# A change to a kernel

A Trainium2 kernel in Tile. Each change is traced through the code before it is run; then its result is given, and at the end why.

## The inputs

From the reference program:

~~~python
D_MODEL = 1024
BATCH = 1
SEQ = 1024
DEPTH = 1
HEAD_DIM = 64
ROPE_THETA = 10000.0
EPS = 1e-6
ATTN_SCALE = HEAD_DIM ** -0.5
Q_BLOCK = 128
DSA_HEADS = 8
DSA_Q_RANK = 256
DSA_KV_RANK = 128
IDX_HEADS = 8
IDX_DIM = 64
IDX_SCALE = IDX_HEADS ** -0.5 * IDX_DIM ** -0.5
DSA_TOPK_MAX = 256
NSA_HEADS = 8
NSA_KV_HEADS = 2
NSA_GROUP = NSA_HEADS // NSA_KV_HEADS
CMP_BLOCK = 32
CMP_STRIDE = 16
SLC_BLOCK = 64
SLC_COUNT = 16
WINDOW = 512
FORCE_BONUS = 1e4
MIX_WIDTH = DSA_HEADS * HEAD_DIM + NSA_HEADS * HEAD_DIM
IN_SIZES = (DSA_Q_RANK, DSA_KV_RANK, IDX_DIM, IDX_HEADS,
            NSA_HEADS * HEAD_DIM, 3 * 2 * NSA_KV_HEADS * HEAD_DIM, NSA_HEADS * 3)
IN_WIDTH = sum(IN_SIZES)
MEM_LEN = 256
XATTN_HEADS = 4
XATTN_HEAD_DIM = 128
D_FF = 4 * D_MODEL
kernel_name = "hybrid_dsa_nsa_memory_block"
~~~

The reference program's inputs, by name, type and shape:

~~~text
x: float32 [1, 1024, 1024]
mem: float32 [1, 256, 1024]
norm1_g: float32 [1, 1024]
w_in: float32 [1, 1024, 1760]
dsa_cq_g: float32 [1, 256]
dsa_ckv_g: float32 [1, 128]
w_dsa_uq: float32 [1, 256, 512]
w_dsa_ukv: float32 [1, 128, 128]
w_idx_q: float32 [1, 256, 512]
idx_k_ln_g: float32 [1, 64]
idx_k_ln_b: float32 [1, 64]
dsa_qn_g: float32 [1, 64]
dsa_kn_g: float32 [1, 64]
nsa_cmp_pe: float32 [1, 2, 32, 64]
w_nsa_cmp: float32 [1, 2, 32, 64, 64]
nsa_qn_g: float32 [1, 64]
nsa_kn_g: float32 [1, 3, 64]
w_out: float32 [1, 1024, 1024]
norm2_g: float32 [1, 1024]
mem_norm_g: float32 [1, 1024]
w_xq: float32 [1, 1024, 512]
w_xk: float32 [1, 1024, 512]
w_xv: float32 [1, 1024, 512]
xq_norm_g: float32 [1, 128]
xk_norm_g: float32 [1, 128]
w_xo: float32 [1, 512, 1024]
norm3_g: float32 [1, 1024]
w_ff_in: float32 [1, 1024, 4096]
w_ff_out: float32 [1, 4096, 1024]
~~~

## The kernel

This version passes the check below. Parts that the changes do not touch are left out, as marked.

~~~python
import math
from contextlib import ExitStack
import numpy as np
import concourse.bass as bass
import concourse.tile as tile
from concourse import mybir
F32 = mybir.dt.float32
F32R = mybir.dt.float32r
BF16 = mybir.dt.bfloat16
U32 = mybir.dt.uint32
I32 = mybir.dt.int32
I16 = mybir.dt.int16
U16 = mybir.dt.uint16
AF = mybir.ActivationFunctionType
ALU = mybir.AluOpType
AX = mybir.AxisListType
PSUM = bass.MemoryType.PSUM
DRAM = bass.MemoryType.DRAM
P = 128
L = 1024
DM = 1024
NT = L // P
PARTS = ((0, 4), (4, 4))
EPS = 1e-6
BIG = 1e30
TOPK = 256
IDX_SCALE = 8 ** -0.5 * 64 ** -0.5
XSCALE = 128 ** -0.5
NCMP = 63
KG = 2
NS = 4
G = 2
RINGS = {
    "p1": {"x4": 5, "st": 2, "relu": 4, "wraw": 4, "whi": 6, "wlo": 6, "c8": 4, "c4": 2, "kraw": 5, "pc": 2},
    "p2": {"x4": 5, "st": 1, "relu": 2, "whi": 4, "wlo": 4, "c8": 3, "c4": 1, "kraw": 4, "pc": 2},
    "dn": {"b4": 4, "h": 8, "relu": 2, "wraw": 2, "whi": 4, "wlo": 4},
    "res": {"b4": 4, "g": 2},
    "d2": {"b4": 2, "h": 8, "relu": 2, "whi": 4, "wlo": 4},
    "d3": {"h": 16, "relu": 2, "wraw": 4, "whi": 10, "wlo": 10},
}
PSUMS = {"p1": {"D": 4, "M": 3, "C": 1}, "main": {"S": 2, "PT": 2, "PV": 1, "D": 2, "M": 1}}
TAGS = {"p1": ("D", "M", "C"), "p2": ("D", "M", "D"), "dn": ("D", "M"), "d2": ("S", "PT"), "d3": ("D", "M")}
PLAN_HEAD = ("ag", "av")
PLAN_MAIN = ("ag",)
PLAN_TAIL = ("ag", "av")
SLC, WIN, DSA, IDX = 0, 2, 4, 5
_INS = ["x", "mem", "norm1_g", "w_in", "dsa_cq_g", "dsa_ckv_g", "w_dsa_uq", "w_dsa_ukv", "w_idx_q", "idx_k_ln_g",
# ... lines 48 to 73 left out
TC_ARGS = {"schedule_with_timeline_sim": True}
PACES = (1.35, 1.35, 1.35, 1.75, 1.75)
REST = 70.0
def drain(gen):
    for _ in gen:
        pass
# ... lines 80 to 93 left out
def merge(a, b):
    drain(beside(*a, *b))
def together(att, fill, projected):
    da = df = lead = 0.0
    tile_, need, part, pace = -1, -2, 0, PACES[0]
# ... lines 99 to 120 left out
def chain(*gens):
    for x in gens:
        yield from x
def alternate(*streams):
    streams = list(streams)
    i = 0
    while streams:
        i %= len(streams)
        w = next(streams[i], None)
        if w is None:
            streams.pop(i)
        else:
            i += 1
            yield w
def take(gen, amount):
    done = 0.0
    while done < amount:
        w = next(gen, None)
        if w is None:
            return
        done += w
        yield w
def build(nc, tc, I, C, out):
    v, s, g, te = nc.vector, nc.scalar, nc.gpsimd, nc.tensor
    ctx = ExitStack()
    W = {n: I[n][0] for n in I}
    cst = ctx.enter_context(tc.tile_pool(name="cst", bufs=1))
    dr = ctx.enter_context(tc.tile_pool(name="dr", bufs=1, space=DRAM))
    psum = {"pool": None, "n": None}
    at_pool = tc.tile_pool(name="at", bufs=1, side="right", reuse_waits="tile")
    at = at_pool.__enter__()
    sp_pool = tc.tile_pool(name="sp", bufs=1, side="right", reuse_waits="tile")
    srow = sp_pool.__enter__()
    p1_pool, p1_psum = tc.tile_pool(name="p1", bufs=1, reuse_waits="tile"), tc.tile_pool(name="ps1", bufs=1, space=PSUM)
    p1 = p1_pool.__enter__()
    psum.update(pool=p1_psum.__enter__(), n=PSUMS["p1"])
    def pst(tag, shape):
        return psum["pool"].tile(shape, F32, tag=tag, name="ps" + tag, bufs=psum["n"][tag],
                                 padded_shape=[P, 512 // int(np.prod(shape[2:]))] + list(shape[2:]))
    def ring(pool, tag, shape, dt=F32):
        n = RINGS[pool.name if isinstance(pool.name, str) else "dn"][tag]
        return pool.tile(shape, dt, tag=tag, name=tag, bufs=n)
    def row(ap):
        return ap[None, :]
    def const(name, shape, pool=cst):
        t = pool.tile(shape, F32, tag=name, name=name)
        nc.sync.dma_start(t, C[name])
        return t
    def const16(name, shape):
        t = at.tile(shape, BF16, tag=name, name=name)
        f = ring(p1, "x4", shape)
        nc.sync.dma_start(f, C[name])
        v.tensor_copy(t, f)
        return t
    def bcast(name, src, w):
        t = cst.tile([P, w], F32, tag=name, name=name)
        nc.sync.dma_start(t, src.to_broadcast([P, w]))
        return t
    def swap(x):
        return halves(x)[..., ::-1, :]
    def halves(x):
        if len(x.shape) == 2:
            return x.rearrange("p (j i) -> p j i", j=2)
        return x.rearrange("p h (j i) -> p h j i", j=2)
    def mm(o, a, b, start, stop):
        te.matmul(o, a, b, start=start, stop=stop)
    def small(pool, tag, w, dt=F32, bufs=2, p=P):
        return pool.tile([p, w], dt, tag=tag, name=tag, bufs=bufs)
    late = {"x": ring(p1, "x4", [P, DM])}
    nc.sync.dma_start(late["x"], I["x"][0, 0:P, :])
    ident = const("c_ident", [P, P])
    mhalf = cst.tile([P, 1], F32, tag="mhalf", name="mhalf")
    v.memset(mhalf, -0.5)
    def rsqrt_of(pool, ss, n, w, tag):
        ms = small(pool, tag + "ms", w)
        v.tensor_scalar(ms, ss, 1.0 / n, EPS, op0=ALU.mult, op1=ALU.add)
        r = small(pool, tag + "r", w)
        g.tensor_tensor(r, ms, mhalf[:, 0:1].to_broadcast([P, w]), op=ALU.pow)
        return r
    def split_ps(src, hi, lo):
        s.activation(hi, src, AF.Copy)
        v.tensor_tensor(lo, src, hi, op=ALU.subtract)
    plan = {"i": 0, "w": PLAN_MAIN}
    def split_w(raw, hi, lo):
        h, l = plan["w"][plan["i"] % len(plan["w"])]
        plan["i"] += 1
        if h == "a":
            s.activation(hi, raw, AF.Copy)
        elif h == "v":
            v.tensor_copy(hi, raw)
        else:
            g.tensor_scalar(hi, raw, 1.0, 1.0, op0=ALU.mult, op1=ALU.mult)
        (v if l == "v" else g).tensor_tensor(lo, raw, hi, op=ALU.subtract)
    def load_w(pool, shape, *srcs):
        raw = ring(pool, "wraw", shape)
        for dst, src in srcs:
            nc.sync.dma_start(dst(raw), src)
        hi, lo = ring(pool, "whi", shape, F32R), ring(pool, "wlo", shape, F32R)
        split_w(raw, hi, lo)
        return hi, lo
    wholes = {"i": 0}
    def load_whole(pool, shape, *srcs):
        wholes["i"] += 1
        raw = ring(pool, ("whi", "wlo")[wholes["i"] % 2], shape)
        for dst, src in srcs:
            nc.sync.dma_start(dst(raw), src)
        return [raw]
    turns = {"i": 0}
    def to_T(pool, x_t, xs, nk, turn=False):
        for c in range(0, nk, 4):
            m = min(4, nk - c)
# ... lines 232 to 241 left out
    def norm_T(pool, x_t, gb, xs):
        ss = small(at, "nss", 1)
        xn = ring(pool, "x4", [P, DM])
        s.activation(xn, x_t, AF.Square, accum_out=ss)
        r = rsqrt_of(at, ss, DM, 1, "n")
        v.scalar_tensor_tensor(xn, x_t, r[:, 0:1], gb, op0=ALU.mult, op1=ALU.mult)
        to_T(pool, xn, xs, DM // P)
    def norm_T2(pool, x_t, gb, xs):
        ss = small(pool, "nss", 1)
        s.activation(xs[0], x_t.rearrange("p (k c) -> p k c", c=P), AF.Square, accum_out=ss)
        r = rsqrt_of(pool, ss, DM, 1, "n")
        for c in range(0, DM, 512):
            xn = ring(pool, "relu", [P, 512])
            v.scalar_tensor_tensor(xn, x_t[:, c:c + 512], r[:, 0:1], gb[c // 512], op0=ALU.mult, op1=ALU.mult)
            to_T(pool, xn, [x[:, c // P:c // P + 4] for x in xs], 4)
    def weights(pool, xs, nk, wsrc, parts):
        w = sum(n for _, n in parts)
        for k0 in range(0, nk, KG):
            kn = min(KG, nk - k0)
            srcs, o = [], 0
            for c0, n in parts:
                srcs.append((lambda r, o=o, n=n: r[:, :, o:o + n],
                             wsrc[k0 * P:(k0 + kn) * P, c0:c0 + n].rearrange("(k p) n -> p k n", p=P)))
                o += n
            ws = load_w(pool, [P, kn, w], *srcs) if len(xs) == 2 else load_whole(pool, [P, kn, w], *srcs)
            for k in range(kn):
                yield [x[:, k, :] for x in ws]
    def gemm(pool, xs, nk, nt, wsrc, chunks, consume, begun=None):
        for ci, parts in enumerate(chunks):
            w = sum(n for _, n in parts)
# ... lines 272 to 285 left out
    def xT(pool, nt, whole=False):
        parts = [pool.tile([P, DM // P, nt * P], F32 if whole else F32R, tag="x" + n, name="x" + n)
                 for n in ("h" if whole else "hl")]
        return (parts, [lambda t, k, x=x: x[:, k, t * P:(t + 1) * P] for x in parts],
                lambda t: [x[:, :, t * P:(t + 1) * P] for x in parts])
    def gain(pool, src, tag="x4"):
        gb = ring(pool, tag, [P, DM])
        nc.sync.dma_start(gb, row(src).to_broadcast([P, DM]))
        return gb
    def gain2(pool, src):
        gs = [ring(pool, "h", [P, 512]) for _ in range(2)]
        for i, gb in enumerate(gs):
            nc.sync.dma_start(gb, row(src[i * 512:(i + 1) * 512]).to_broadcast([P, 512]))
        return gs
    qraw = [[[dr.tile([P, n, 256], F32, tag=f"q{k}{t}{c}", name=f"q{k}{t}{c}") for c in range(2)] for t, n in PARTS]
            for k in range(3)]
    oT_dr = [[dr.tile([P, P], F32, tag=f"o{t}{c}", name=f"o{t}{c}") for c in range(8)] for t in range(NT)]
    KX = [[dr.tile([P, 2, 256], F32R, tag=f"KX{a}{c}", name=f"KX{a}{c}") for c in range(2)] for a in range(2)]
    VX = [[dr.tile([P, 2, 256], F32R, tag=f"VX{a}{c}", name=f"VX{a}{c}") for c in range(2)] for a in range(2)]
    x2_dr = [dr.tile([P, DM], F32, tag=f"x2{t}", name=f"x2{t}") for t in range(NT)]
    ahead = {0: late["x"]}
    def load_x(x_t, t):
        return nc.sync.dma_start(x_t, I["x"][0, t * P:(t + 1) * P, :])
    def norm_ahead(pool):
        gb = gain(pool, W["norm1_g"])
        for t in range(4, 8):
            ss = small(at, "nss", 1)
            s.activation(ring(pool, "x4", [P, DM]), ahead[t], AF.Square, accum_out=ss)
            r = rsqrt_of(at, ss, DM, 1, "n")
            v.scalar_tensor_tensor(ahead[t], ahead[t], r[:, 0:1], gb, op0=ALU.mult, op1=ALU.mult)
            yield 1.0
    def project(pool, part, late, st):
# ... lines 318 to 340 left out
        KT = []
# ... lines 342 to 355 left out
        def stage_q(k, c, t, pt):
            if t == 0:
                qst[:] = [ring(pool, "st", [P, nt, 256])]
            if k != 1 and t % 2 == part:
                v.tensor_copy(qst[0][:, t, :], pt)
            else:
                s.activation(qst[0][:, t, :], pt, AF.Copy)
            if t == nt - 1:
                nc.sync.dma_start(qraw[k][part][c], qst[0])
        def consume(ci, t, pt):
            T = t0 + t
# ... lines 367 to 398 left out
            if ci in (5, 6):
                b = ci - 5
                V = st["V"][b]
                s.activation(kraw[t][:, 2 * b:2 * b + 2, :], pt[:, :128].rearrange("p (a d) -> p a d", d=64), AF.Copy)
                split_ps(pt[:, 128:256].rearrange("p (a d) -> p a d", d=64), V[:, T, :, 0, :], V[:, T, :, 1, :])
        def w_in(chunks, first, begun=None):
            return gemm(pool, xf, DM // P, nt, W["w_in"], chunks,
                        lambda ci, t, pt: consume(ci + first, t, pt), begun)
        def consume_kv(ci, t, pt):
            s.activation(kraw[t][:, DSA, :], pt[:, :64], AF.Copy)
            split_ps(pt[:, 64:128], st["Vd"][:, t0 + t, 0, :], st["Vd"][:, t0 + t, 1, :])
        def k_prep():
            for t in range(nt):
                T = t0 + t
                kr = kraw[t]
                ta = ring(pool, "relu", [P, 6, 64])
                s.activation(ta, kr, AF.Square)
                ss = small(pool, "kss", 6)
                v.tensor_reduce(ss, ta, axis=AX.X, op=ALU.add)
                r = rsqrt_of(pool, ss, 64, 6, "k")
                v.tensor_tensor(kr, kr, r[:, :, None].to_broadcast([P, 6, 64]), op=ALU.mult)
                g.tensor_tensor(kr, kr, kg[:, 0:6, :], op=ALU.mult)
                g.tensor_tensor(kr[:, IDX, :], kr[:, IDX, :], lnb, op=ALU.add)
                tb = ring(pool, "relu", [P, 6, 64])
                g.tensor_tensor(halves(ta), halves(kr), cos[:, T, None, None, :].to_broadcast([P, 6, 2, 32]), op=ALU.mult)
                v.tensor_tensor(halves(tb), swap(kr), halves(sin[:, T, :])[:, None, :, :].to_broadcast([P, 6, 2, 32]),
                                op=ALU.mult)
                kd = ring(pool, "x4", [P, 6, 2, 64])
                v.tensor_tensor(kd, ta[:, :, None, :].to_broadcast([P, 6, 2, 64]),
                                tb[:, :, None, :].to_broadcast([P, 6, 2, 64]), op=ALU.add)
                for h0, hn in ((0, 4), (4, 2)):
                    p2 = pst("M", [P, hn, P])
                    for h in range(hn):
                        te.transpose(p2[:, h, :], kd[:, h0 + h, :, :].rearrange("p b d -> p (b d)"), ident)
                    dst = st["K"][:, h0:h0 + hn, T * P:(T + 1) * P]
                    s.activation(dst, p2, AF.Copy)
                    v.tensor_tensor(dst[64:128], p2[64:128], dst[64:128], op=ALU.subtract)
                for u in range(4 if part + t == 0 else 0):
                    ahead[4 + u] = small(srow, "S", L, bufs=NS)
                    tc.keep_in_program_order(load_x(ahead[4 + u], 4 + u))
                yield 1.0
        KT += [ring(pool, "c8", [P, 2, nt * P + (0 if part else 16)]) for _ in range(2)]
        for kv in range(0 if part else 2):
            p3 = pe[:, kv, :].rearrange("p (a l) -> p a l", a=2)
            g.tensor_copy(KT[kv][0:64, :, nt * P:], p3[0:64])
            g.tensor_copy(KT[kv][64:128, :, nt * P:nt * P + 15], p3[64:128, :, 1:])
        yield from w_in([[(968, 256)]], 4, begun)
        yield from w_in([[(0, 256)], [(256, 200), (1736, 24)]], 0)
        pair_ = (w_in([[(1224, 256)], [(1480, 256)]], 5), compress(pool, part, KT, pe, st, ctab))
        yield from (alternate if part == 0 else chain)(*pair_)
        yield from gemm(pool, [lambda t, k, c=c: c[:, t, :] for c in ckv], 1, nt,
                        W["w_dsa_ukv"], [[(0, 128)]], consume_kv)
        yield from alternate(w_in([[(456, 256)], [(712, 256)]], 2), k_prep())
        ups = chain(*[gemm(pool, [lambda t, k, c=c: c[:, t, k, :] for c in cq], 2, nt,
                           W[name], [[(0, 256)], [(256, 256)]],
                           lambda ci, t, pt, k=k: stage_q(k, ci, t, pt)) for k, name in ((0, "w_dsa_uq"), (2, "w_idx_q"))])
        yield from ups if whole else alternate(ups, norm_ahead(pool))
    def compress(pool, part, KT, pe, st, ctab):
        t0, nt = PARTS[part]
        m0, nm = t0 * 8, nt * 8
        wc = W["w_nsa_cmp"].rearrange("k l d e -> k d l e")
        for kv in range(2):
            n = nm + (1 if part == 0 else 0)
            cp = pst(TAGS[pool.name][2], [P, 2, n])
            raw = ring(pool, "x4", [P, 8, 2, 64])
            for j in range(2):
# ... lines 465 to 469 left out
            cb = st["cb"][kv]
            if part == 0:
                b1 = small(pool, "cb1", 1, p=64)
                s.activation(b1, cp[64:128, 1, nm:n], AF.Copy)
                v.tensor_tensor(cb, cp[0:64, 0, nm:n], b1, op=ALU.add)
            cT = st["cT"][kv]
            s.activation(cT[:, :, m0:m0 + nm], cp[0:64, :, 0:nm], AF.Identity, bias=cb[:, 0:1])
            c1 = ring(pool, "relu", [P, 2, nm])[0:64]
            s.activation(c1, cp[64:128, :, 0:nm], AF.Copy)
            skip = 1 if part == 0 else 0
            dst = cT[:, :, m0 + skip - 1:m0 + nm - 1]
            v.tensor_tensor(dst, dst, c1[:, :, skip:], op=ALU.add)
            p2 = pst("M", [P, P])
            if kv == 0:
                te.transpose(p2[:, 0:64], cT.rearrange("p a n -> p (a n)"), ident[0:64, 0:64])
                ta = ring(pool, "relu", [P, 6, 64])
                ss = small(pool, "kcss", 1)
                s.activation(ta[:, 0, :], p2[:, 0:64], AF.Copy)
                s.activation(ta[:, 1, :], p2[:, 0:64], AF.Square, accum_out=ss)
                r = rsqrt_of(pool, ss, 64, 1, "kc")
                v.tensor_tensor(ta[:, 1, :], ta[:, 0, :], ctab[:, 0, :], op=ALU.mult)
                v.tensor_tensor(halves(ta[:, 2, :]), swap(ta[:, 0, :]), halves(ctab[:, 1, :]), op=ALU.mult)
                v.tensor_tensor(ta[:, 1, :], ta[:, 1, :], ta[:, 2, :], op=ALU.add)
                kcd = ta[:, 4:6, :]
                v.tensor_scalar(kcd, ta[:, 1:2, :].to_broadcast([P, 2, 64]), r[:, 0:1], None, op0=ALU.mult)
                p3 = pst("M", [P, 2, 64])
                te.transpose(p3.rearrange("p a n -> p (a n)"), kcd.rearrange("p a n -> p (a n)"), ident)
                Kc = st["Kc"][part] = at.tile([P, 2, 64], F32R, tag="Kc", name="Kc", bufs=len(PARTS))
                s.activation(Kc, p3, AF.Copy)
                v.tensor_tensor(Kc[64:128], p3[64:128], Kc[64:128], op=ALU.subtract)
            else:
                Vc = st["Vc"][part] = at.tile([64, 2, 2, 64], F32R, tag="Vc", name="Vc", bufs=len(PARTS))
                for gg in range(2):
                    te.transpose(p2[0:64, gg * 64:(gg + 1) * 64], cT[:, gg, :], ident[0:64, 0:64])
                split_ps(p2[0:64, :].rearrange("p (a d) -> p a d", a=2), Vc[:, :, 0, :], Vc[:, :, 1, :])
            yield 1.0
    def part_of(t):
        return max(i for i, (a, _) in enumerate(PARTS) if a <= t)
    def q_prep(aw, t, kind, hg):
        q = small(aw, "qin", 256, bufs=1).rearrange("p (h d) -> p h d", d=64)
        part = part_of(t)
        nc.sync.dma_start(q, qraw[kind][part][hg][:, t - PARTS[part][0], :].rearrange("p (h d) -> p h d", d=64))
        ta = small(aw, "qta", 256, bufs=1).rearrange("p (h d) -> p h d", d=64)
        tb = small(aw, "qtb", 256, bufs=1).rearrange("p (h d) -> p h d", d=64)
        if kind == 2:
            A, B = cos[:, t, None, None, :].to_broadcast([P, 4, 2, 32]), sin[:, t, :]
        else:
            tab = small(aw, "qtab", 128, bufs=1).rearrange("p (a d) -> p a d", d=64)
            g.tensor_tensor(halves(tab[:, 0, :]), halves(qg[:, kind, :]), cos[:, t, None, :].to_broadcast([P, 2, 32]), op=ALU.mult)
            g.tensor_tensor(tab[:, 1, :], sin[:, t, :], qgs[:, kind, :], op=ALU.mult)
            A, B = halves(tab[:, 0, :])[:, None, :, :].to_broadcast([P, 4, 2, 32]), tab[:, 1, :]
            s.activation(ta, q, AF.Square)
            ss, r = small(aw, "qss", 4), small(aw, "qr", 4)
            v.tensor_reduce(ss, ta, axis=AX.X, op=ALU.add)
            g.tensor_scalar(ss, ss, 64 * EPS, None, op0=ALU.add)
            g.tensor_tensor(r, ss, mhalf[:, 0:1].to_broadcast([P, 4]), op=ALU.pow)
            g.tensor_tensor(q, q, r[:, :, None].to_broadcast([P, 4, 64]), op=ALU.mult)
        g.tensor_tensor(halves(ta), halves(q), A, op=ALU.mult)
        v.tensor_tensor(halves(tb), swap(q), halves(B)[:, None, :, :].to_broadcast([P, 4, 2, 32]), op=ALU.mult)
        qd = small(aw, "qd", 512, bufs=1).rearrange("p (h b d) -> p h b d", h=4, b=2)
        v.tensor_tensor(qd[:, :, 0, :], ta, tb, op=ALU.add)
        g.tensor_tensor(qd[:, :, 1, :], ta, tb, op=ALU.add)
        own = ("iqh", "iql", 1) if kind == 2 else ("qh", "ql", 2)
        qh = aw.tile([P, 4, P], F32R, tag=own[0], name=own[0], bufs=own[2])
        ql = aw.tile([P, 4, P], F32R, tag=own[1], name=own[1], bufs=own[2])
        p2 = pst("PT", [P, 4, P])
        for h in range(4):
            te.transpose(p2[:, h, :], qd[:, h, :, :].rearrange("p b d -> p (b d)"), ident)
        split_ps(p2, qh, ql)
        return qh, ql
    def chunks_of(n):
        if n <= 4:
            return [(0, n)]
        a = (n + 1) // 2
        return [(0, a), (a, n - a)]
    def index_mask(aw, st, t):
        Wd = (t + 1) * P
        acc = small(aw, "isc", L, bufs=1)
        for hg in range(2):
            qh, ql = q_prep(aw, t, 2, hg)
            for h in range(4):
                for c, n in chunks_of(t + 1):
                    sp = pst("S", [P, n * P])
                    mv = st["K"][:, IDX, c * P:(c + n) * P]
                    mm(sp, qh[:, h, :], mv, True, False)
                    mm(sp, ql[:, h, :], mv, False, True)
                    r = small(aw, "ir", 512)
                    s.activation(r[:, :n * P], sp, AF.Relu)
                    dst = acc[:, c * P:(c + n) * P]
                    w = st["wi"][:, t, hg * 4 + h:hg * 4 + h + 1]
                    if hg == 0 and h == 0:
                        v.tensor_scalar(dst, r[:, :n * P], w, None, op0=ALU.mult)
                    else:
                        v.scalar_tensor_tensor(dst, r[:, :n * P], w, dst, op0=ALU.mult, op1=ALU.add)
                yield 0.15 * (t + 1)
        sc = acc[:, :Wd]
        v.tensor_tensor(acc[:, t * P:Wd], acc[:, t * P:Wd], causal[:, 384:512], op=ALU.subtract)
        bits = sc.bitcast(I16).rearrange("p (n b) -> p n b", b=2)
        mask = small(aw, "dmask", L, BF16)[:, :Wd]
        sgn = mask.bitcast(I16)
        hi, lo = small(aw, "tkh", L, U16, 1)[:, :Wd], small(aw, "tkl", L, U16, 1)[:, :Wd]
        v.tensor_scalar(sgn, bits[:, :, 1], 0.0, -1.0, op0=ALU.is_lt, op1=ALU.mult)
        v.scalar_tensor_tensor(hi.bitcast(I16), sgn, -32768, bits[:, :, 1], op0=ALU.bitwise_or, op1=ALU.bitwise_xor)
        v.tensor_tensor(lo.bitcast(I16), bits[:, :, 0], sgn, op=ALU.bitwise_xor)
        cnt, low = small(aw, "tkc", 1), small(aw, "tkf", 1)
        over, tks, need = st["tko"], st["tks"], small(aw, "tkg", 2)
        th = small(aw, "tkt", 2)
        v.memset(need[:, 0:1], 2.0 * TOPK - 1.0 - Wd)
        for half, src in enumerate((hi, lo)):
            nd = need[:, half:half + 1]
            if half == 1:
                v.tensor_scalar(low, th[:, 0:1], -1.0, None, op0=ALU.mult)
                v.tensor_scalar(mask, hi, low, None, op0=ALU.is_gt, op1=ALU.add, accum_out=cnt)
                v.tensor_scalar(nd, cnt, -2.0, 2.0 * TOPK - 1.0 - Wd, op0=ALU.mult, op1=ALU.add)
                v.scalar_tensor_tensor(lo, hi, low, lo, op0=ALU.is_equal, op1=ALU.mult)
            for b in range(15, -1, -1):
                i = 15 - b
                s.activation(mask, src, AF.Sign, bias=tks[:, i, 1:2], accum_out=over[:, 0:1])
                v.scalar_tensor_tensor(small(aw, "tkj", 3), over, nd, tks[:, i, :], op0=ALU.is_gt, op1=ALU.mult,
                                       accum_out=tks[:, i + 1, 1:2] if b else th[:, half:half + 1])
                yield 0.1
        ti = small(aw, "tki", 2, U32)
# ... lines 592 to 598 left out
        eq = hi.bitcast(BF16)
        v.tensor_scalar(mask, sc, thf, None, op0=ALU.is_gt, op1=ALU.add, accum_out=cnt)
        v.tensor_scalar(cnt, cnt, -1.0, float(TOPK), op0=ALU.mult, op1=ALU.add)
        v.tensor_scalar(eq, sc, thf, None, op0=ALU.is_equal)
        v.tensor_tensor_scan(sc, eq, eq, 0.0, op0=ALU.add, op1=ALU.bypass)
        v.scalar_tensor_tensor(eq, sc, cnt[:, 0:1], eq, op0=ALU.is_le, op1=ALU.mult)
        v.tensor_tensor(mask, mask, eq, op=ALU.add)
        v.tensor_scalar(mask, mask, 1.0, -BIG, op0=ALU.subtract, op1=ALU.mult)
        st["dm"][t] = mask
        yield 0.1
    def scores(aw, qh, ql, K, kt0, nk, mask, gate):
        sums = small(aw, "sums", 2)
        Ss = []
        for hh in range(2):
            S = small(srow, "S", L, bufs=NS)[:, :nk * P]
            mn = small(aw, "mn", 2, bufs=4)
            for i, (c, n) in enumerate(chunks_of(nk)):
                sp = pst("S", [P, n * P])
                mv = K(kt0 + c, kt0 + c + n)
                mm(sp, qh[hh], mv, True, False)
                mm(sp, ql[hh], mv, False, True)
                dst = S[:, c * P:(c + n) * P]
                m = mask(c, n)
                low = mn[:, i:i + 1]
                if m is None:
                    v.tensor_scalar(dst, sp, 1.0, mn[:, 0:1] if i else None, op0=ALU.mult, op1=ALU.min, accum_out=low)
                else:
                    v.tensor_tensor_reduce(out=dst, in0=sp, in1=m, scale=1.0, scalar=mn[:, 0:1] if i else 3e38,
                                           op0=ALU.add, op1=ALU.min, accum_out=low)
            s.activation(S, S, AF.Exp, bias=low, scale=-1.0, accum_out=sums[:, hh:hh + 1])
            Ss.append(S)
        v.reciprocal(sums, sums)
        for hh in range(2):
            g.tensor_scalar(Ss[hh], Ss[hh], sums[:, hh:hh + 1], 1.0 if gate is None else gate[:, hh:hh + 1],
                            op0=ALU.mult, op1=ALU.mult)
        return Ss
    def values(aw, pv, Ss, V, kt0, nk, first, last):
        for c in range(0, nk, 2):
            n = min(2, nk - c)
            p2 = pst("PT", [P, n, 2, P])
            for j in range(n):
                for hh, S in enumerate(Ss):
                    te.transpose(p2[:, j, hh, :], S[:, (c + j) * P:(c + j + 1) * P], ident)
            ph = aw.tile([P, 2, 2, P], F32R, tag="ph", name="ph", bufs=2)[:, :n]
            pl = aw.tile([P, 2, 2, P], F32R, tag="pl", name="pl", bufs=2)[:, :n]
            split_ps(p2, ph, pl)
            for j in range(n):
                kt = c + j
                vv = V(kt0 + kt)
                mm(pv, vv, ph[:, j], first and kt == 0, False)
                mm(pv, vv, pl[:, j], False, last and kt == nk - 1)
    def finish(aw, t, c, pv):
        oc = small(aw, "oc", 256)[0:64].rearrange("p (h q) -> p h q", h=2)
        s.activation(oc, pv[64:128], AF.Copy)
        v.tensor_tensor(oc, pv[0:64], oc, op=ALU.add)
        nc.sync.dma_start(oT_dr[t][c].rearrange("(h d) q -> d h q", h=2), oc)
    def pair(qh, ql, p):
        i = 2 * p
        return [qh[:, i + a, :] for a in range(2)], [ql[:, i + a, :] for a in range(2)]
    def causal_mask(t):
        return lambda c, n: causal[:, 512 - n * P:] if c + n == t + 1 else None
    def gate_of(st, t, h0, n, br):
        return st["gi"][:, t, :].rearrange("p (h b) -> p h b", b=3)[:, h0:h0 + n, br]
    def nsa(aw, st, t):
        kt0 = max(0, t - 4)
        def win_mask(c, n):
            if kt0 + c + n == t + 1:
                return causal[:, 512 - n * P:]
            return window[:, :n * P] if c == 0 and t >= 4 else None
        def cmp_scores(q, hg, p):
            a = pair(*q, p)
            sp = pst("S", [P, 2, 64])
            S = small(aw, "cS", P).rearrange("p (h n) -> p h n", h=2)
            mn, sums = small(aw, "cmn", 2), small(aw, "csum", 2)
            for h in range(2):
                mm(sp[:, h, :], a[0][h], st["Kc"][part_of(t)][:, hg, :], True, False)
                mm(sp[:, h, :], a[1][h], st["Kc"][part_of(t)][:, hg, :], False, True)
            for h in range(2):
                v.tensor_tensor_reduce(out=S[:, h, :], in0=sp[:, h, :], in1=cmask[:, t, :], scale=1.0, scalar=1e29,
                                       op0=ALU.add, op1=ALU.min, accum_out=mn[:, h:h + 1])
            for h in range(2):
                s.activation(S[:, h, :], S[:, h, :], AF.Exp, bias=mn[:, h:h + 1], scale=-1.0,
                             accum_out=sums[:, h:h + 1])
            v.tensor_scalar(sums, sums, 1e-30, None, op0=ALU.max)
            v.reciprocal(sums, sums)
            gate = gate_of(st, t, hg * 4 + 2 * p, 2, 0)
            for h in range(2):
                g.tensor_scalar(S[:, h, :], S[:, h, :], sums[:, h:h + 1], gate[:, h:h + 1], op0=ALU.mult, op1=ALU.mult)
            return S
        def cmp_values(pv, hg, S):
            p2 = pst("PT", [64, 2, P])
            for h in range(2):
                te.transpose(p2[:, h, :], S[:, h, :], ident)
            ph = aw.tile([P, 2, 2, P], F32R, tag="ph", name="cph", bufs=2)[0:64, 0]
            pl = aw.tile([P, 2, 2, P], F32R, tag="pl", name="cpl", bufs=2)[0:64, 0]
            split_ps(p2, ph, pl)
            vc = st["Vc"][part_of(t)][:, hg, :, :].rearrange("p l d -> p (l d)")
            mm(pv, vc, ph, True, False)
            mm(pv, vc, pl, False, False)
        for hg in range(2):
            units = []
            for p in range(2):
                acc = []
                def start(S, acc=acc, hg=hg):
                    acc.append(pst("PV", [P, 2, P]))
                    cmp_values(acc[0], hg, S)
                units.append((0.3, lambda q, hg=hg, p=p: cmp_scores(q, hg, p), 0.9, start))
                for b, (kt, mk) in enumerate(((0, causal_mask(t)), (kt0, win_mask))):
                    nk = t + 1 - kt
                    def sc(q, b=b, kt=kt, mk=mk, nk=nk, hg=hg, p=p):
                        return scores(aw, *pair(*q, p), lambda c, e: st["K"][:, 2 * b + hg, c * P:e * P], kt, nk, mk,
                                      gate_of(st, t, hg * 4 + 2 * p, 2, b + 1))
                    def va(Ss, b=b, kt=kt, nk=nk, hg=hg, p=p, acc=acc):
                        values(aw, acc[0], Ss, lambda k: st["V"][b][:, k, hg, :, :].rearrange("p l d -> p (l d)"),
                               kt, nk, False, b == 1)
                        if b == 1:
                            finish(aw, t, 4 + hg * 2 + p, acc[0])
                    units.append((0.25 * nk, sc, 0.45 * nk, va))
            yield (lambda hg=hg: q_prep(aw, t, 1, hg)), units
    def dsa(aw, st, t):
        for hg in range(2):
            units = []
            for p in range(2):
                def sc(q, p=p):
                    mk = causal_mask(t)
                    if t >= 2:
                        mk = lambda c, n: st["dm"][t][:, c * P:(c + n) * P]
                    return scores(aw, *pair(*q, p), lambda c, e: st["K"][:, DSA, c * P:e * P], 0, t + 1, mk, None)
                def va(Ss, hg=hg, p=p):
                    pv = pst("PV", [P, 2, P])
                    values(aw, pv, Ss, lambda k: st["Vd"][:, k, :, :].rearrange("p l d -> p (l d)"), 0, t + 1, True, True)
                    finish(aw, t, hg * 2 + p, pv)
                units.append((0.25 * (t + 1), sc, 0.45 * (t + 1), va))
            yield (lambda hg=hg: q_prep(aw, t, 0, hg)), units
    def attention(aw, st):
        groups = [(t, x) for t in range(NT) for x in chain(nsa(aw, st, t), dsa(aw, st, t))]
        q = groups[0][1][0]()
        late = None
        for i, (t, (_, units)) in enumerate(groups):
            nq = None
            for j, (ws, sc, wv, va) in enumerate(units):
                Ss = sc(q)
                done = t if late is None else late[3]
                yield done, ws
                if late is not None:
                    late[1](late[2])
                    yield done, late[0]
                late = (wv, va, Ss, t)
                if j == len(units) // 2 - 1 and i + 1 < len(groups):
                    nq = groups[i + 1][1][0]()
                    yield t, 0.7
# ... lines 750 to 752 left out
    def tile_work(t):
        return 4 * (1.2 + 0.7 * (t + 1) + 0.7 * min(t + 1, 5)) + 4 * 0.7 * (t + 1) + 2.8
    def attend(aw, st):
        main = attention(aw, st)
        held = []
        def of_tile(t):
            while True:
                x = held.pop() if held else next(main, None)
                if x is None:
                    return
                if x[0] > t:
                    held.append(x)
                    return
                yield x[1]
# ... lines 767 to 785 left out
        def consume_v(ci, t, pt):
            hl = ring(pool, "h", [P, 2, 256], F32R)
            split_ps(pt, hl[:, 0, :], hl[:, 1, :])
            for a in range(2):
                g.dma_start(VX[a][ci][:, t, :], hl[:, a, :])
# ... lines 791 to 806 left out
    def residual_add(x2):
        def add_to(ci, t, pt):
            w = pt.shape[-1]
            dst = x2[t][:, ci * w:(ci + 1) * w]
            v.tensor_tensor(dst, pt, dst, op=ALU.add)
        return add_to
    def between(pool, t0, nt, x2s, keep, res=None, then=None):
# ... lines 814 to 896 left out
            def add_to(ci, t, pt):
                cs = slice(ci * 256, (ci + 1) * 256)
                v.tensor_tensor(kept[t][:, cs], pt, x2[t][:, cs], op=ALU.add)
        last = gemm(pool, [lambda t, k: xo[:, k, t * P:(t + 1) * P]], 4, nt, W["w_xo"], four, add_to)
        yield from alternate(last, then()) if then else last
        for t in range(nt):
            if keep:
                x2s[t0 + t] = x2[t]
            elif t0 + t not in x2s:
                nc.sync.dma_start(x2_dr[t0 + t], x2[t])
    def pre_norms(pool, made, x2s):
        made["x"] = xT(pool, 4)
        made["g"] = gain2(pool, W["norm3_g"])
# ... lines 910 to 925 left out
        for c in range(2):
# ... lines 927 to 929 left out
            yield 0.5
    def mlp(pool, t0, nt, x2s, made):
        x2 = []
        for t in range(nt):
# ... lines 934 to 986 left out
    def mlp_tail(pool, res, x2s, t0, gb3):
        x2 = {}
        (xh, xl), _, xt_of = xT(pool, 4)
        def start(t):
            if t0 + t in x2s:
                x2[t] = x2s[t0 + t]
            else:
                x2[t] = ring(res, "b4", [P, DM])
                nc.sync.dma_start(x2[t], x2_dr[t0 + t])
            norm_T2(pool, x2[t], gb3, xt_of(t))
# ... lines 997 to 1017 left out
        def down(pt, hs, ws, us):
            for f, ((hh, hl), (wh, wl)) in enumerate(zip(hs, ws)):
                mm(pt, hh[:, us], wh, f == 0, False)
                mm(pt, hh[:, us], wl, False, False)
                mm(pt, hl[:, us], wh, False, f == len(hs) - 1)
        def group(f4, ts, last):
# ... lines 1024 to 1033 left out
            for c in range(2):
# ... lines 1035 to 1044 left out
                for t in ts:
                    pt = pst(TAGS[pool.name][0], [P, 512])
                    down(pt, hs, ws, slice((t - ts[0]) * P, (t - ts[0] + 1) * P))
                    v.tensor_tensor(x2[t][:, cs], pt, x2[t][:, cs], op=ALU.add)
                    if last:
                        nc.sync.dma_start(out[0, (t0 + t) * P:(t0 + t + 1) * P, cs], x2[t][:, cs])
# ... lines 1051 to 1062 left out
    def pe_stack():
        pe = p1.tile([P, 2, 32], F32, tag="pe", name="pe")
        pe2 = ring(p1, "relu", [P, 2, 2, 64])
        for j in range(2):
            nc.sync.dma_start(pe2[0:32, :, j, :], W["nsa_cmp_pe"].rearrange("k l d -> l k d"))
        pp = pst("M", [P, 2, 32])
        for kv in range(2):
            te.transpose(pp[:, kv, :], pe2[0:32, kv, :, :].rearrange("p a d -> p (a d)"), ident[0:32, 0:32])
        s.activation(pe, pp, AF.Copy)
        return pe
    st = {
        "K": at.tile([P, 6, L], F32R, tag="K", name="K"),
        "V": [at.tile([P, NT, 2, 2, 64], F32R, tag=f"V{b}", name=f"V{b}") for b in range(2)],
        "Vd": at.tile([P, NT, 2, 64], F32R, tag="Vd", name="Vd"),
        "Kc": {},
        "Vc": {},
        "cT": [at.tile([64, 2, 64], F32, tag=f"cT{kv}", name=f"cT{kv}") for kv in range(2)],
        "cb": [at.tile([64, 1], F32, tag=f"cb{kv}", name=f"cb{kv}") for kv in range(2)],
        "wi": at.tile([P, NT, 8], F32, tag="wi", name="wi"),
        "gi": at.tile([P, NT, 24], F32, tag="gi", name="gi"),
        "dm": {},
        "ix": set(),
    }
    st["tks"] = at.tile([P, 16, 3], F32, tag="tks", name="tks")
    st["tko"] = at.tile([P, 3], F32, tag="tko", name="tko")
# ... lines 1088 to 1092 left out
    for kv in range(2):
        v.memset(st["cT"][kv], 0.0)
    plan["w"] = PLAN_HEAD
    head = project(p1, 0, late, st)
    for _ in range(PARTS[0][1]):
        next(head)
    cos = const("c_cos", [P, NT, 32], at)
    sin = const("c_sin", [P, NT, 64], at)
    qg = at.tile([P, 3, 64], F32, tag="qg", name="qg")
    nc.sync.dma_start(qg[:, 0, :], row(W["dsa_qn_g"]).to_broadcast([P, 64]))
    nc.sync.dma_start(qg[:, 1, :], row(W["nsa_qn_g"]).to_broadcast([P, 64]))
    nc.sync.dma_start(qg[:, 2, :], W["nsa_kn_g"][0:1].to_broadcast([P, 64]))
    v.tensor_scalar(qg[:, 0:2, :], qg[:, 0:2, :], -1.0, None, op0=ALU.mult)
    qgs = at.tile([P, 3, 64], F32, tag="qgs", name="qgs")
# ... lines 1107 to 1110 left out
    cmask = const16("c_cmask", [P, NT, 64])
# ... lines 1112 to 1116 left out
    psum.update(pool=ctx.enter_context(tc.tile_pool(name="ps", bufs=1, reuse_waits="tile", space=PSUM)), n=PSUMS["main"])
    aw_pool = tc.tile_pool(name="aw", bufs=1, side="right", reuse_waits="tile")
    dn_pool = tc.tile_pool(name="dn", bufs=1, reuse_waits="tile")
    aw = aw_pool.__enter__()
    projected = []
    late["x2s"] = {}
    def fill():
        for part in range(1, len(PARTS)):
            with tc.tile_pool(name="p2", bufs=1, reuse_waits="tile") as p2:
# ... lines 1126 to 1132 left out
        x2s, made = {}, {}
# ... lines 1134 to 1143 left out
    res_pool = tc.tile_pool(name="res", bufs=1, side="right", reuse_waits="tile")
# ... lines 1145 to 1148 left out
    d2_pool = tc.tile_pool(name="d2", bufs=1, side="right", reuse_waits="tile")
# ... lines 1150 to 1156 left out
    with tc.tile_pool(name="d3", bufs=1, reuse_waits="tile") as d3:
# ... lines 1158 to 1160 left out
def kernel(**inputs):
# ... lines 1162 to 1165 left out
    for name in _INS:
        a = np.ascontiguousarray(inputs[name])
        arrays[f"in_{name}_dram"] = a
        I[name] = nc.dram_tensor(f"in_{name}_dram", a.shape, mybir.dt.from_np(a.dtype), kind="ExternalInput").ap()
    for name, a in shape_constants().items():
        a = np.ascontiguousarray(a)
        arrays[f"in_{name}_dram"] = a
        C[name] = nc.dram_tensor(f"in_{name}_dram", a.shape, mybir.dt.from_np(a.dtype), kind="ExternalInput").ap()
    out = nc.dram_tensor("out_0_dram", (1, L, DM), F32, kind="ExternalOutput").ap()
# ... lines 1175 to 1179 left out
~~~

## The check

Each version is built for the chip and then run in the instruction-level simulator with its race detector on. The run must end, and the outputs must be finite and agree with the reference within bounds. A version can fail by a data race, a semaphore race, a deadlock, NaN or inf, wrong values, a read of memory that it has not written, or a refusal by the build. The simulator fills memory that was never written with NaN and refuses most reads of bytes that still belong to an earlier tile. Tile gives a tile its slot at its first write; tiles of one tag take their slots in the order in which the code first writes them, while other ready work may be reordered; a deadlock over slots is found when the kernel is built.

## Change 1, to the kernel above

~~~diff
--- before.py
+++ after.py
@@ -27,6 +27,7 @@
 IDX_SCALE = 8 ** -0.5 * 64 ** -0.5
 XSCALE = 128 ** -0.5
 NCMP = 63
+KC = 64
 KG = 2
 NS = 4
 G = 2
@@ -426,11 +427,11 @@
                 kd = ring(pool, "x4", [P, 6, 2, 64])
                 v.tensor_tensor(kd, ta[:, :, None, :].to_broadcast([P, 6, 2, 64]),
                                 tb[:, :, None, :].to_broadcast([P, 6, 2, 64]), op=ALU.add)
-                for h0, hn in ((0, 4), (4, 2)):
+                for h0, hn in ((0, 2), (2, 4)):
                     p2 = pst("M", [P, hn, P])
                     for h in range(hn):
                         te.transpose(p2[:, h, :], kd[:, h0 + h, :, :].rearrange("p b d -> p (b d)"), ident)
-                    dst = st["K"][:, h0:h0 + hn, T * P:(T + 1) * P]
+                    dst = st["K"][:, :, T * P:(T + 1) * P] if h0 else st["Ks"][:, :, KC + T * P:KC + (T + 1) * P]
                     s.activation(dst, p2, AF.Copy)
                     v.tensor_tensor(dst[64:128], p2[64:128], dst[64:128], op=ALU.subtract)
                 for u in range(4 if part + t == 0 else 0):
@@ -494,14 +495,19 @@
                 v.tensor_scalar(kcd, ta[:, 1:2, :].to_broadcast([P, 2, 64]), r[:, 0:1], None, op0=ALU.mult)
                 p3 = pst("M", [P, 2, 64])
                 te.transpose(p3.rearrange("p a n -> p (a n)"), kcd.rearrange("p a n -> p (a n)"), ident)
-                Kc = st["Kc"][part] = at.tile([P, 2, 64], F32R, tag="Kc", name="Kc", bufs=len(PARTS))
+                if part == 0:
+                    Kc = st["Ks"][:, :, 0:KC]
+                else:
+                    Kc = st["Kc"] = at.tile([P, 2, 64], F32R, tag="Kc", name="Kc")
                 s.activation(Kc, p3, AF.Copy)
                 v.tensor_tensor(Kc[64:128], p3[64:128], Kc[64:128], op=ALU.subtract)
             else:
-                Vc = st["Vc"][part] = at.tile([64, 2, 2, 64], F32R, tag="Vc", name="Vc", bufs=len(PARTS))
+                Vc = st["Vc"][part] = at.tile([P, 2, 2, 64], F32R, tag="Vc", name="Vc", bufs=len(PARTS))
+                cd = ring(pool, "relu", [P, 2, 2, 64])[0:64]
+                g.tensor_copy(cd, cT[:, :, None, :].to_broadcast([64, 2, 2, 64]))
                 for gg in range(2):
-                    te.transpose(p2[0:64, gg * 64:(gg + 1) * 64], cT[:, gg, :], ident[0:64, 0:64])
-                split_ps(p2[0:64, :].rearrange("p (a d) -> p a d", a=2), Vc[:, :, 0, :], Vc[:, :, 1, :])
+                    te.transpose(p2[:, gg * 64:(gg + 1) * 64], cd[:, gg, :, :].rearrange("p a n -> p (a n)"), ident[0:64, 0:64])
+                split_ps(p2.rearrange("p (a d) -> p a d", a=2), Vc[:, :, 0, :], Vc[:, :, 1, :])
             yield 1.0
     def part_of(t):
         return max(i for i, (a, _) in enumerate(PARTS) if a <= t)
@@ -550,7 +556,7 @@
             for h in range(4):
                 for c, n in chunks_of(t + 1):
                     sp = pst("S", [P, n * P])
-                    mv = st["K"][:, IDX, c * P:(c + n) * P]
+                    mv = st["K"][:, IDX - WIN, c * P:(c + n) * P]
                     mm(sp, qh[:, h, :], mv, True, False)
                     mm(sp, ql[:, h, :], mv, False, True)
                     r = small(aw, "ir", 512)
@@ -606,24 +612,33 @@
         v.tensor_scalar(mask, mask, 1.0, -BIG, op0=ALU.subtract, op1=ALU.mult)
         st["dm"][t] = mask
         yield 0.1
-    def scores(aw, qh, ql, K, kt0, nk, mask, gate):
+    def chunks_cmp(n):
+        if n <= 3:
+            return [(0, n)]
+        a = 2 if n < 6 else 3
+        return [(0, a)] + [(a + c, m) for c, m in chunks_of(n - a)]
+    def scores(aw, qh, ql, K, kt0, nk, mask, gate, first=None):
         sums = small(aw, "sums", 2)
         Ss = []
         for hh in range(2):
             S = small(srow, "S", L, bufs=NS)[:, :nk * P]
-            mn = small(aw, "mn", 2, bufs=4)
-            for i, (c, n) in enumerate(chunks_of(nk)):
-                sp = pst("S", [P, n * P])
-                mv = K(kt0 + c, kt0 + c + n)
+            mn = small(aw, "mn", 3, bufs=4)
+            for i, (c, n) in enumerate(chunks_cmp(nk) if first else chunks_of(nk)):
+                lead = KC if first and i == 0 else 0
+                sp = pst("S", [P, lead + n * P])
+                mv = K(kt0 + c, kt0 + c + n, lead)
                 mm(sp, qh[hh], mv, True, False)
                 mm(sp, ql[hh], mv, False, True)
+                if lead:
+                    first(hh, sp[:, :lead])
+                    sp = sp[:, lead:]
                 dst = S[:, c * P:(c + n) * P]
                 m = mask(c, n)
                 low = mn[:, i:i + 1]
                 if m is None:
-                    v.tensor_scalar(dst, sp, 1.0, mn[:, 0:1] if i else None, op0=ALU.mult, op1=ALU.min, accum_out=low)
+                    v.tensor_scalar(dst, sp, 1.0, mn[:, i - 1:i] if i else None, op0=ALU.mult, op1=ALU.min, accum_out=low)
                 else:
-                    v.tensor_tensor_reduce(out=dst, in0=sp, in1=m, scale=1.0, scalar=mn[:, 0:1] if i else 3e38,
+                    v.tensor_tensor_reduce(out=dst, in0=sp, in1=m, scale=1.0, scalar=mn[:, i - 1:i] if i else 3e38,
                                            op0=ALU.add, op1=ALU.min, accum_out=low)
             s.activation(S, S, AF.Exp, bias=low, scale=-1.0, accum_out=sums[:, hh:hh + 1])
             Ss.append(S)
@@ -659,61 +674,67 @@
         return lambda c, n: causal[:, 512 - n * P:] if c + n == t + 1 else None
     def gate_of(st, t, h0, n, br):
         return st["gi"][:, t, :].rearrange("p (h b) -> p h b", b=3)[:, h0:h0 + n, br]
+    def keys(plane):
+        if plane < WIN:
+            return lambda c, e, lead: st["Ks"][:, plane, KC + c * P - lead:KC + e * P]
+        return lambda c, e, lead: st["K"][:, plane - WIN, c * P:e * P]
     def nsa(aw, st, t):
         kt0 = max(0, t - 4)
         def win_mask(c, n):
             if kt0 + c + n == t + 1:
                 return causal[:, 512 - n * P:]
             return window[:, :n * P] if c == 0 and t >= 4 else None
-        def cmp_scores(q, hg, p):
-            a = pair(*q, p)
-            sp = pst("S", [P, 2, 64])
-            S = small(aw, "cS", P).rearrange("p (h n) -> p h n", h=2)
-            mn, sums = small(aw, "cmn", 2), small(aw, "csum", 2)
+        class Compressed:
+            def __init__(self, hg, p):
+                self.gate = gate_of(st, t, hg * 4 + 2 * p, 2, 0)
+                self.S = small(aw, "cS", 2 * P, bufs=1).rearrange("p (h a n) -> p h a n", h=2, a=2)
+                self.e = self.S[:, :, 1, :]
+                self.mn, self.sums = small(aw, "cmn", 2), small(aw, "csum", 2)
+            def head(self, h, sp):
+                v.tensor_tensor_reduce(out=self.e[:, h, :], in0=sp, in1=cmask[:, t, :], scale=1.0, scalar=1e29,
+                                       op0=ALU.add, op1=ALU.min, accum_out=self.mn[:, h:h + 1])
+                s.activation(self.e[:, h, :], self.e[:, h, :], AF.Exp, bias=self.mn[:, h:h + 1], scale=-1.0,
+                             accum_out=self.sums[:, h:h + 1])
+            def weigh(self):
+                v.tensor_scalar(self.sums, self.sums, 1e-30, None, op0=ALU.max)
+                v.reciprocal(self.sums, self.sums)
+                for h in range(2):
+                    g.tensor_scalar(self.S[:, h, :, :], self.e[:, h, None, :].to_broadcast([P, 2, 64]),
+                                    self.sums[:, h:h + 1], self.gate[:, h:h + 1], op0=ALU.mult, op1=ALU.mult)
+        def cmp_values(pv, hg, S):
+            p2 = pst("PT", [P, 2, P])
             for h in range(2):
-                mm(sp[:, h, :], a[0][h], st["Kc"][part_of(t)][:, hg, :], True, False)
-                mm(sp[:, h, :], a[1][h], st["Kc"][part_of(t)][:, hg, :], False, True)
-            for h in range(2):
-                v.tensor_tensor_reduce(out=S[:, h, :], in0=sp[:, h, :], in1=cmask[:, t, :], scale=1.0, scalar=1e29,
-                                       op0=ALU.add, op1=ALU.min, accum_out=mn[:, h:h + 1])
-            for h in range(2):
-                s.activation(S[:, h, :], S[:, h, :], AF.Exp, bias=mn[:, h:h + 1], scale=-1.0,
-                             accum_out=sums[:, h:h + 1])
-            v.tensor_scalar(sums, sums, 1e-30, None, op0=ALU.max)
-            v.reciprocal(sums, sums)
-            gate = gate_of(st, t, hg * 4 + 2 * p, 2, 0)
-            for h in range(2):
-                g.tensor_scalar(S[:, h, :], S[:, h, :], sums[:, h:h + 1], gate[:, h:h + 1], op0=ALU.mult, op1=ALU.mult)
-            return S
-        def cmp_values(pv, hg, S):
-            p2 = pst("PT", [64, 2, P])
-            for h in range(2):
-                te.transpose(p2[:, h, :], S[:, h, :], ident)
-            ph = aw.tile([P, 2, 2, P], F32R, tag="ph", name="cph", bufs=2)[0:64, 0]
-            pl = aw.tile([P, 2, 2, P], F32R, tag="pl", name="cpl", bufs=2)[0:64, 0]
-            split_ps(p2, ph, pl)
-            vc = st["Vc"][part_of(t)][:, hg, :, :].rearrange("p l d -> p (l d)")
-            mm(pv, vc, ph, True, False)
-            mm(pv, vc, pl, False, False)
+                te.transpose(p2[:, h, :], S[:, h, :, :].rearrange("p a n -> p (a n)"), ident)
+            ph = aw.tile([P, 2, 2, P], F32R, tag="ph", name="cph", bufs=2)[:, 0]
+            s.activation(ph, p2, AF.Copy)
+            v.tensor_tensor(ph[64:128], p2[64:128], ph[64:128], op=ALU.subtract)
+            mm(pv, st["Vc"][part_of(t)][:, hg, :, :].rearrange("p l d -> p (l d)"), ph, True, False)
         for hg in range(2):
             units = []
             for p in range(2):
                 acc = []
-                def start(S, acc=acc, hg=hg):
-                    acc.append(pst("PV", [P, 2, P]))
-                    cmp_values(acc[0], hg, S)
-                units.append((0.3, lambda q, hg=hg, p=p: cmp_scores(q, hg, p), 0.9, start))
                 for b, (kt, mk) in enumerate(((0, causal_mask(t)), (kt0, win_mask))):
                     nk = t + 1 - kt
                     def sc(q, b=b, kt=kt, mk=mk, nk=nk, hg=hg, p=p):
-                        return scores(aw, *pair(*q, p), lambda c, e: st["K"][:, 2 * b + hg, c * P:e * P], kt, nk, mk,
-                                      gate_of(st, t, hg * 4 + 2 * p, 2, b + 1))
-                    def va(Ss, b=b, kt=kt, nk=nk, hg=hg, p=p, acc=acc):
+                        if t == PARTS[1][0] and (hg, p, b) == (0, 0, 0):
+                            s.activation(st["Ks"][:, :, 0:KC], st["Kc"], AF.Copy)
+                        cmp = Compressed(hg, p) if b == 0 else None
+                        Ss = scores(aw, *pair(*q, p), keys(2 * b + hg), kt, nk, mk,
+                                    gate_of(st, t, hg * 4 + 2 * p, 2, b + 1), cmp and cmp.head)
+                        if cmp:
+                            cmp.weigh()
+                        return Ss, cmp
+                    def va(made, b=b, kt=kt, nk=nk, hg=hg, p=p, acc=acc):
+                        Ss, cmp = made
+                        if b == 0:
+                            acc.append(pst("PV", [P, 2, P]))
+                            cmp_values(acc[0], hg, cmp.S)
                         values(aw, acc[0], Ss, lambda k: st["V"][b][:, k, hg, :, :].rearrange("p l d -> p (l d)"),
                                kt, nk, False, b == 1)
                         if b == 1:
                             finish(aw, t, 4 + hg * 2 + p, acc[0])
-                    units.append((0.25 * nk, sc, 0.45 * nk, va))
+                    more = (0.3, 0.9) if b == 0 else (0.0, 0.0)
+                    units.append((0.25 * nk + more[0], sc, 0.45 * nk + more[1], va))
             yield (lambda hg=hg: q_prep(aw, t, 1, hg)), units
     def dsa(aw, st, t):
         for hg in range(2):
@@ -723,7 +744,7 @@
                     mk = causal_mask(t)
                     if t >= 2:
                         mk = lambda c, n: st["dm"][t][:, c * P:(c + n) * P]
-                    return scores(aw, *pair(*q, p), lambda c, e: st["K"][:, DSA, c * P:e * P], 0, t + 1, mk, None)
+                    return scores(aw, *pair(*q, p), keys(DSA), 0, t + 1, mk, None)
                 def va(Ss, hg=hg, p=p):
                     pv = pst("PV", [P, 2, P])
                     values(aw, pv, Ss, lambda k: st["Vd"][:, k, :, :].rearrange("p l d -> p (l d)"), 0, t + 1, True, True)
@@ -1071,10 +1092,10 @@
         s.activation(pe, pp, AF.Copy)
         return pe
     st = {
-        "K": at.tile([P, 6, L], F32R, tag="K", name="K"),
+        "Ks": at.tile([P, 2, KC + L], F32R, tag="Ks", name="Ks"),
+        "K": at.tile([P, 4, L], F32R, tag="K", name="K"),
         "V": [at.tile([P, NT, 2, 2, 64], F32R, tag=f"V{b}", name=f"V{b}") for b in range(2)],
         "Vd": at.tile([P, NT, 2, 64], F32R, tag="Vd", name="Vd"),
-        "Kc": {},
         "Vc": {},
         "cT": [at.tile([64, 2, 64], F32, tag=f"cT{kv}", name=f"cT{kv}") for kv in range(2)],
         "cb": [at.tile([64, 1], F32, tag=f"cb{kv}", name=f"cb{kv}") for kv in range(2)],
~~~

### Trace

1. Hunks in order.
 - `KC = 64` is new.
 - `k_prep` regroups its transposes as (0,2),(2,4) and writes `Ks` or the four-plane `K`.
 - `compress` puts part 0's compressed keys in `Ks[:, :, 0:KC]` and part 1's in a single `Kc`. `Vc` grows to 128 partitions through a new `relu` tile `cd`.
 - `index_mask` reads plane `IDX - WIN`.
 - `scores` gains `chunks_cmp`, `first`, a `lead` and a three-wide `mn`.
 - `nsa` replaces the compressed unit by class `Compressed` (`cS` bufs 2 to 1) and one matmul in `cmp_values`, and adds a copy of `Kc` at t=4.
 - `dsa` uses `keys(DSA)`.
 - `st` gets `Ks`, a smaller `K`, and no `Kc` dict.

2. Plane indices. `kd` holds SLC 0,1, WIN 2,3, DSA 4, IDX 5. The group (0,2) has `p2` [P,2,128] and goes to `Ks[:, :, 64+128T : 64+128(T+1)]`. The group (2,4) goes to K planes 0..3. For T=7 the Ks slice ends at 64+1024 = 1088, its width. `keys(2*b+hg)` gives planes 0,1 from Ks and 2,3 as K[0,1]; `keys(DSA)` is K[2]; the indexer reads K[3]. Readers and writers agree.

3. PSUM width. With `first`, the tile is `[P, lead + n*P]` inside a 512-column pad. With `first`, among the trips of `chunks_cmp` are:
 - nk=1: (0,1), 192 columns.
 - nk=3: (0,3), 448.
 - nk=4: (0,2),(2,2).
 - nk=5: (0,2),(2,3).
 - nk=7: (0,3),(3,4), so 448 and 512.
 - nk=8: a=3, and `chunks_of(5)` gives (0,3),(3,2), hence (3,3),(6,2).

 No chunk passes 512 columns, the one-bank limit of the Trainium skill's PSUM page. Three chunks need `mn[:, 0:3]`, which is allocated. Each chunk takes `mn[:, i-1:i]`, so the minimum is carried across all three and `low` is the last. The causal chunk is always the last: 6+2 = 8 at t=7, and `causal[:, 512 - n * P:]` matches its width.

4. The moving operand at i=0 is `Ks[:, plane, KC + 0 - 64 : KC + e*P]`, that is 0 to 64+128e: compressed keys, then the selected branch's keys from kt0=0. The first 64 result columns go to `head` and `sp[:, lead:]` is the rest. Window calls pass no `first`, so lead is 0. The indices close.

5. Does anyone write `Ks[:, :, 0:64]` before t=0 reads it? Part 0's `compress` does, with `s.activation(Kc, p3, AF.Copy)` and the subtraction on rows 64:128. The head projection's `compress` and `k_prep` share one generator, so both are needed for tile 0 as before.

6. Can part 1's compressed keys overwrite the front too soon, while tiles 0..3 still need part 0's? `compress` for part 1 writes the separate `Kc` tile. The front changes only at `s.activation(st["Ks"][:, :, 0:KC], st["Kc"], AF.Copy)`, guarded by t==4 and (0,0,0). `groups` runs in tile order, so every tile-3 nsa score is emitted earlier; Tile's tracking makes the copy wait for those reads and the t=4 matmuls wait for the copy. It copies both planes, so hg=1 and t=5..7 are covered. Values already rounded to F32R stay the same in a Copy.

7. Is `st["Kc"]` present at that call? The removed first unit looked up `st["Kc"][part_of(t)]` in its `sc` at the same position. `sc` of the first t=4 unit runs while the previous tile's `late` is pending. The new first unit also reads K columns of T=4, which the removed code first did in its second unit. That second `sc` ran on the resume that ended tile 3, two pulls after the first unit's `sc`. Further, `q_prep` for t=4 is emitted earlier still, inside tile 3's last dsa group, and reads `qraw[1][1][0]`. In `project` that is staged by `w_in` chunks 2,3, after `compress` and alternating with `k_prep`, whose first trip is T=4. `together` is partly left out; the printed order supports the read.

8. `cS` with one buffer. The emission is sc(b0,p0), previous va, sc(b1,p0), va(b0,p0), sc(b0,p1). The second `Compressed` is first written after va(b0,p0) has emitted the transposes that read the first. No later instruction is needed to free the slot, so no cycle follows. `srow` S holds two tiles for the pending unit and two for the new one, four in all, equal to NS. PV is taken in va(b0) and released by `finish` in va(b1), before the next va(b0).

9. `weigh` overlaps itself: input `self.e[:, h, None, :]` broadcast over a, output all of `S[:, h, :, :]`, with e at a=1. Does a write destroy an element still to be read? The first 64 outputs land in a=0, outside the input. Outputs 64..127 replace e[n] at its second and last read. The instruction is on GpSimd, and the split of one tensor over two ports is a VectorE mode in the Trainium skill's VectorE page, so that reversal does not apply. An ascending stream and a read-all-first model give the same values.

10. `cmp_values`. The transpose of [P,128] yields rows 0:64 and 64:128 both holding the probabilities. `ph` becomes hi on all rows, then rows 64:128 become p2 − hi. The subtraction has one PSUM input and everything starts at partition 64. With Vc duplicated over both row halves, a 128-row contraction gives V·hi + V·lo, the sum of the two removed matmuls. Output rows stay (l d). `start=True` stands on this sole matmul, and `values` continues with first=False.

11. Duplicated Vc: `cd` is `[0:64]` of a [P,2,2,64] ring tile, 1024 B, below the 1536 B of `[P,6,64]` on the same tag. GpSimd copies `cT[:, :, None, :]`, SBUF to SBUF. Transposing the [64,128] slice with `ident[0:64,0:64]` fills p2 [128, 64] for each gg, so all 128 columns and rows are written before `split_ps`. With two `relu` slots in p2 the order is c1, ta, c1, cd; each earlier user is finished by instructions emitted before the next claim.

12. Space. K was 24576 B; Ks 8704 + K 16384 = 25088, up 512. Kc goes from 1024 to 512, down 512. cS stays 2×512 = 1×1024. `mn` grows by 4 B per buffer before padding. The total is unchanged apart from that, and Vc has the same bytes per partition.

13. Python scope: `Compressed` closes over `t`, `aw`, `st` of `nsa`; `cmp and cmp.head` is the bound method or None. The nsa groups now have four units and their prefetch falls at j=1, still once per group.

14. Weighing: no fault was found. The riskiest access is the front of Ks at the switch to part 1, closed by the separate `Kc` tile and the guarded copy at t==4; next is the overlapping `weigh`, closed by placing e at a=1. The residue is the unseen pacing in `together`. The forecast is a pass.

Verdict before the run: it passes the check (chance of passing: 87 in 100).

### Result

The version passed the check. It also gave the right result on a Trainium2 chip.

## Why change 1 passed

A near version produced NaN or inf:

~~~text
NonfiniteError: dt.float32@S_13988_set:[[1024, 128], [1, 1024]]_acted has 2 nonfinite elements, 0.00152587890625%
~~~

From that version to this one:

~~~diff
--- before.py
+++ after.py
@@ -637,7 +637,7 @@
                 low = mn[:, i:i + 1]
                 if m is None:
-                    v.tensor_scalar(dst, sp, 1.0, mn[:, 0:1] if i else None, op0=ALU.mult, op1=ALU.min, accum_out=low)
+                    v.tensor_scalar(dst, sp, 1.0, mn[:, i - 1:i] if i else None, op0=ALU.mult, op1=ALU.min, accum_out=low)
                 else:
-                    v.tensor_tensor_reduce(out=dst, in0=sp, in1=m, scale=1.0, scalar=mn[:, 0:1] if i else 3e38,
+                    v.tensor_tensor_reduce(out=dst, in0=sp, in1=m, scale=1.0, scalar=mn[:, i - 1:i] if i else 3e38,
                                            op0=ALU.add, op1=ALU.min, accum_out=low)
             s.activation(S, S, AF.Exp, bias=low, scale=-1.0, accum_out=sums[:, hh:hh + 1])
~~~

The place most easily broken is the running minimum in `scores`. `chunks_cmp(8)` gives (0,3), (3,3), (6,2); every smaller count up to 7 gives at most two chunks, and `chunks_of` never gives more than two. So three chunks occur only for the selected branch at t=7.

`low` is the last chunk's accumulator and becomes the bias of `s.activation(S, S, AF.Exp, bias=low, scale=-1.0, ...)`. The exponent is low − S, at most 0 only if `low` is the minimum over all chunks. `mn[:, i - 1:i]` carries each result into the next chunk. With `mn[:, 0:1]` the third chunk starts from chunk 0's minimum, so columns 384 to 767 are left out. Where one of them lies far enough below, the exponential overflows.

The message fits: an `S` tile read as 128 rows of 1024 has 131072 elements, and 2 of them are 0.00152587890625%. The width 1024 is nk=8, and `_acted` points to the activation; that these are scores of columns 384 to 767 is likely, not printed. The old `mn[:, 0:1]` was sound before the change because i reached only 1. The rule comes from the code; the message confirms it.

The trace in hindsight. The forecast was right. Step 3 decided it: it unrolled nk=8 into three chunks and saw that "the minimum is carried across all three", which is the very line the near version lacks. Step 14 ranked the `Ks` front and `weigh` as the riskiest and left this one out.

Step 7 leaned on left-out lines: that chunks 2 and 3 of `w_in` stage `qraw[1]` sits in the unprinted part of `consume`, and the pacing is in `together`. Step 9 argued the in-place broadcast from element order on GpSimd without a page that states it. The pass and the right result on the chip settle both for this kernel only.

To carry over. When a change lets a loop split into three chunks where it had two, check that a running minimum takes the previous chunk's result and not the first's, by unrolling the largest count.
